# A change to a kernel

A Trainium2 kernel in raw Bass. Each change is traced through the code before it is run; then its result is given, and at the end why.

## The inputs

From the reference program:

~~~python
D_MODEL = 1024
BATCH = 1
SEQ = 512
DEPTH = 2
D_MIX = D_MODEL
RET_HEADS = 8
RET_DK = 64
RET_DV = 64
RET_CHUNK = 128
ROPE_BASE = 10000.0
NSA_HEADS = 8
NSA_KV_HEADS = 2
NSA_GROUP = NSA_HEADS // NSA_KV_HEADS
NSA_DH = 64
CMP_BLOCK = 32
CMP_STRIDE = 16
CMP_HIDDEN = 4 * NSA_DH
SLC_BLOCK = 64
SLC_TOPN = 16
WINDOW = 512
Q_BLOCK = 128
D_FF = 2816
CONV_WIDTH = 3
RMS_EPS = 1e-6
SEL_FORCE = 1e3
NEG_INF = -1e30
IN_SPLITS = (RET_HEADS * RET_DK, RET_HEADS * RET_DK, RET_HEADS * RET_DV, RET_HEADS * RET_DV, NSA_HEADS * NSA_DH, 6 * NSA_KV_HEADS * NSA_DH, 3 * NSA_HEADS)
IN_COLS = 2 * RET_HEADS * RET_DK + 2 * RET_HEADS * RET_DV + NSA_HEADS * NSA_DH + 6 * NSA_KV_HEADS * NSA_DH + 3 * NSA_HEADS
kernel_name = 'hybrid_retnet_nsa_convffn_sandwich'
_drawn_inputs = setup_inputs
def setup_inputs(seed: int = 0) -> dict:
    key = jax.random.key(seed)
    ks = jax.random.split(key, 24)
    nrm = lambda k, shape, s: jax.random.normal(k, shape, jnp.float32) * s
    gain = lambda k: 1.0 + 0.05 * jax.random.normal(k, (DEPTH, D_MODEL), jnp.float32)
    L = CMP_BLOCK * NSA_DH
    return {
        'x': nrm(ks[0], (BATCH, SEQ, D_MODEL), 1.0),
        'ln_mix_pre': gain(ks[1]),
        'ln_mix_post': gain(ks[2]),
        'ln_ffn_pre': gain(ks[3]),
        'ln_ffn_post': gain(ks[4]),
        'w_in': nrm(ks[5], (DEPTH, D_MODEL, IN_COLS), D_MODEL ** -0.5),
        'w_out': nrm(ks[6], (DEPTH, D_MIX, D_MODEL), D_MIX ** -0.5),
        'cmp_k_pos': nrm(ks[7], (DEPTH, CMP_BLOCK, NSA_DH), 0.1),
        'cmp_k_w1': nrm(ks[8], (DEPTH, L, CMP_HIDDEN), L ** -0.5),
        'cmp_k_b1': nrm(ks[9], (DEPTH, CMP_HIDDEN), 0.01),
        'cmp_k_w2': nrm(ks[10], (DEPTH, CMP_HIDDEN, NSA_DH), CMP_HIDDEN ** -0.5),
        'cmp_k_b2': nrm(ks[11], (DEPTH, NSA_DH), 0.01),
        'cmp_v_pos': nrm(ks[12], (DEPTH, CMP_BLOCK, NSA_DH), 0.1),
        'cmp_v_w1': nrm(ks[13], (DEPTH, L, CMP_HIDDEN), L ** -0.5),
        'cmp_v_b1': nrm(ks[14], (DEPTH, CMP_HIDDEN), 0.01),
        'cmp_v_w2': nrm(ks[15], (DEPTH, CMP_HIDDEN, NSA_DH), CMP_HIDDEN ** -0.5),
        'cmp_v_b2': nrm(ks[16], (DEPTH, NSA_DH), 0.01),
        'ffn_w_up': nrm(ks[17], (DEPTH, D_MODEL, 2 * D_FF), D_MODEL ** -0.5),
        'ffn_conv_w': nrm(ks[18], (DEPTH, CONV_WIDTH, 2 * D_FF), CONV_WIDTH ** -0.5),
        'ffn_conv_b': nrm(ks[19], (DEPTH, 2 * D_FF), 0.01),
        'ffn_w_down': nrm(ks[20], (DEPTH, D_FF, D_MODEL), D_FF ** -0.5),
    }
def setup_inputs(seed=0):
    import zlib
    import numpy as np
    out = dict(_drawn_inputs(seed))
    spreads = {}
    factors = {'cmp_k_pos': 6.716,
     'cmp_k_b1': 64.0,
     'cmp_k_b2': 64.0,
     'cmp_v_b1': 8.0,
     'cmp_v_b2': 4.471,
     'ffn_conv_b': 4.197}
    for name, (base, spread) in spreads.items():
        noise = np.random.default_rng([zlib.crc32(name.encode()), seed]).standard_normal(out[name].shape)
        drawn = base * np.exp(spread * noise) if base else spread * noise
        out[name] = jnp.asarray(drawn.astype(out[name].dtype))
    for name, factor in factors.items():
        out[name] = (out[name] * factor).astype(out[name].dtype)
    return out
~~~

## The kernel

This version passes the check below. Parts that the changes do not touch are left out, as marked.

~~~python
from contextlib import ExitStack
import numpy as np
import concourse.bass as bass
from concourse import mybir
F32 = mybir.dt.float32
F32R = mybir.dt.float32r
BF16 = mybir.dt.bfloat16
ACT = mybir.ActivationFunctionType
ALU = mybir.AluOpType
AXX = mybir.AxisListType.X
P = 128
DEPTH, SEQ, D = 2, 512, 1024
T = SEQ // P
KD = D // P
RH, DK = 8, 64
NH, NKV, DH = 8, 2, 64
G = NH // NKV
CB, CS = 32, 16
NC = (SEQ - CB) // CS + 1
NCP = 32
HID = 4 * DH
FF = 2816
KF = FF // P
# ... lines 24 to 29 left out
CW = 1024
RING = 4
# ... lines 32 to 40 left out
C_UP = C_WO + 8
C_DN = C_UP + 2 * KF
NCH = C_DN + KF
# ... lines 44 to 48 left out
O_DE = O_BD + P
O_ID = O_DE + 4
O_CA = O_ID + P
O_CM = O_CA + P
O_II = O_CM + T * NCP
NCONST = O_II + P // 2
# ... lines 55 to 59 left out
NPAR = Q_CV + 2 * KF * 4
# ... lines 61 to 66 left out
def build(nc, x_in, wstream, gains, pars, b2v_in, consts, x_out):
    ctx = ExitStack()
    with ctx:
        def sb(name, shape, dt=F32, stack=ctx):
            return stack.enter_context(nc.sbuf_tensor(name, shape, dt))
        sems = {}
        def sem(name, per_layer, start=0):
            s = ctx.enter_context(nc.semaphore(name))
            sems[name] = (s, per_layer, start)
            return s
        def upto(s, layer, count):
            per, start = next((n, f) for q, n, f in sems.values() if q is s)
            assert count + start > 0, s
            return layer * per + (count + start)
        const = sb("const", [P, NCONST])
# ... lines 82 to 85 left out
        act_hi = sb("act_hi", [P, KD, SEQ], F32R)
        act_lo = sb("act_lo", [P, KD, SEQ], F32R)
        raw = sb("raw", [P, RING, CW])
        w_hi = sb("w_hi", [P, RING, CW], F32R)
        w_lo = sb("w_lo", [P, RING, CW], F32R)
# ... lines 91 to 112 left out
        VS = sb("VS", [P, T, 2 * NKV, 2 * DH], F32R)
# ... lines 114 to 138 left out
            zs = sb("zs", [P, 16, 2, NKV * NCP], F32R, ret)
            hraw = sb("hraw", [P, HID], F32, ret)
            hid = sb("hid", [P, 2, 2, NKV * NCP], F32, ret)
        with ExitStack() as att:
            pt_h = sb("pt_h", [P, 2, G * P], F32R, att)
            pt_l = sb("pt_l", [P, 2, G * P], F32R, att)
            E = sb("E", [P, EB, G, SEQ], F32, att)
            QS = sb("QS", [P, NH, SEQ], F32R, att)
            KH = sb("KH", [P, 2 * NKV, SEQ], F32R, att)
            KL = sb("KL", [P, 2 * NKV, SEQ], F32R, att)
            o_a = sb("o_a", [DH, G * P], F32, att)
            o_f = sb("o_f", [P, 2, P], F32, att)
            cE = sb("cE", [P, T * NKV * G, NCP], F32, att)
# ... lines 152 to 157 stand in the diff
        nsin = const[:, O_NSIN:O_DM].rearrange("p (t f) -> p t f", t=T)
        dmask = const[:, O_DM:O_XI].rearrange("p (h c) -> p h c", h=RH)
        xi = const[:, O_XI:O_ZE].rearrange("p (a c) -> p a c", a=4)
        zeta = const[:, O_ZE:O_BD]
        bdiag = const[:, O_BD:O_DE]
        decay = const[:, O_DE:O_ID]
        ident = const[:, O_ID:O_CA]
        fold = const[:, O_II:NCONST]
        r32 = lambda ap: ap.bitcast(F32)
        AHEAD = 8
        raw_loaded = [sem(f"raw_loaded{s}", 16 * len(range(s, NCH, RING))) for s in range(RING)]
# ... lines 169 to 175 stand in the diff
        par_loaded = sem("par_loaded", 48)
        sq_done = sem("sq_done", 24, start=1)
        rstd_step = sem("rstd_step", 48, start=1)
        h_ready = sem("h_ready", 8, start=1)
        h_turned = sem("h_turned", 8)
        act_h = sem("act_h", 16)
        act_l = sem("act_l", 16)
        x_step = sem("x_step", 24, start=13)
        t_done = sem("t_done", 15)
        rot_step = sem("rot_step", 32, start=1)
        rv_ready = sem("rv_ready", 4)
        th_ready = sem("th_ready", 4)
# ... lines 188 to 239 left out
        oa_done = sem("oa_done", T * NKV)
        of_done = sem("of_done", 2 * T * NKV)
        oh_done = sem("oh_done", T * NKV)
        ol_done = sem("ol_done", T * NKV)
        wo_done = sem("wo_done", 6)
        cv0 = sem("cv0", 2 * KF)
        cv_step = sem("cv_step", 4 * KF, start=AHEAD)
        gelu_done = sem("gelu_done", KF)
        g_ready = sem("g_ready", KF, start=1)
        gh = sem("gh", KF)
        gl = sem("gl", KF)
        dn_done = sem("dn_done", T - 1)
# ... lines 252 to 257 stand in the diff
        query_tile = lambda v: (T - 1 - v // NKV, v % NKV)
        ITEMS = []
        UNIT_ITEMS = []
        for n, (i, g, b) in enumerate(UNITS):
            at = len(ITEMS)
            ITEMS += [(n, n // 2, j) for j in range(i + 1)]
            if b == 1:
                ITEMS.append((None, n // 2, 0))
            UNIT_ITEMS.append(range(at, len(ITEMS)))
        assert len(ITEMS) == NI
        FIRST_OF_V = {v: min(k for k, it in enumerate(ITEMS) if it[1] == v) for v in range(T * NKV)}
        LAST_OF_V = {v: max(k for k, it in enumerate(ITEMS) if it[1] == v) for v in range(T * NKV)}
        last_turn = lambda n: max(k for k, it in enumerate(ITEMS) if it[0] == n)
        E_AT, E_AFTER, last_user, slot, room = [], [], {}, -1, 0
        for n, (i, g, b) in enumerate(UNITS):
            width = P * (i + 1)
            if room < width or 2 * width > SEQ:
                slot, room, after = (slot + 1) % EB, SEQ, last_user.get((slot + 1) % EB)
            E_AT.append((slot, SEQ - room))
# ... lines 277 to 302 left out
        for what in MID_NORMS:
            RS_MID[what], SQ_MID[what] = rs, sq
            rs, sq = (rs + 3, sq + 2) if what[0] == "post" else (rs + 2, sq + 1)
        def slot_free(eng, s, layer, c):
            before = c - RING if c >= RING else max(range(c, NCH, RING)) - NCH
            eng.wait_ge(s, layer * NCH + (before + 1 + RING))
        def chunk_used(eng, layer, c):
            eng.wait_ge(w_used, layer * NCH + (c + 1 + RING))
        def tile_done(eng, layer, done, block_no, t, last_chunk):
            if t < T - 1:
                eng.wait_ge(done, upto(done, layer, (T - 1) * block_no + t + 1))
            else:
                chunk_used(eng, layer, last_chunk)
# ... lines 316 to 325 stand in the diff
                    sp.dma_start(raw[:, s, :], wstream[layer, c]).then_inc(raw_loaded[s], 16)
                else:
                    sp.wait_ge(lo_ready, layer * NCH + quad * RING + (s + 1))
                    sp.dma_start(raw[:, s, :], wstream[layer, quad * RING + s]).then_inc(raw_loaded[s], 16)
            with sp.Fori(0, DEPTH) as l:
                for c in range(RING):
                    load(l, c, c)
                sp.wait_ge(x_step, upto(x_step, l, 0))
                sp.dma_start(par[:], pars[l]).then_inc(par_loaded, 16)
                sp.dma_start(b2v[:], b2v_in[l, 0:1, :].broadcast_to([NCP, DH])).then_inc(par_loaded, 16)
                sp.dma_start(g_rest[:].rearrange("p a d -> p (a d)"),
                             gains[l, 1:2, :].broadcast_to([P, 3 * D])).then_inc(par_loaded, 16)
                with sp.Fori(1, C_UP // RING) as quad:
                    for s in range(RING):
                        load(l, None, s, quad)
                sp.wait_ge(h_ready, upto(h_ready, l, 4))
                sp.dma_start(g_mix_pre[:], gains[l + 1, 0:1, 0:D].broadcast_to([P, D]))\
                    .then_inc(mixpre_loaded, 16)
                with sp.Fori(C_UP // RING, NCH // RING) as quad:
# ... lines 345 to 348 left out
            for t in range(T):
                sp.wait_ge(x_step, upto(x_step, DEPTH - 1, 12 + 3 * (t + 1)))
                sp.dma_start(x_out[t * P:(t + 1) * P, :], x[:, t, :]).then_inc(stored, 16)
            sp.wait_ge(stored, 16 * T)
            sp.wait_ge(mixpre_loaded, 16 * (DEPTH + 1))
        @block.gpsimd
        def _(pool):
# ... lines 356 to 362 left out
            def split_lo(layer, c):
                s = c % RING
                pool.wait_ge(hi_ready, upto(hi_ready, layer, c + 1))
                slot_free(pool, w_used, layer, c)
                nc.gpsimd.tensor_tensor(w_lo[:, s, :], raw[:, s, :], r32(w_hi[:, s, :]), ALU.subtract)\
                    .then_inc(lo_ready, 1)
            def split_lo_quad(layer, quad):
                for s in range(RING):
                    pool.wait_ge(hi_ready, layer * NCH + quad * RING + (s + 1))
                    pool.wait_ge(w_used, layer * NCH + quad * RING + (s + 1))
                    nc.gpsimd.tensor_tensor(w_lo[:, s, :], raw[:, s, :], r32(w_hi[:, s, :]),
# ... lines 374 to 389 left out
            with pool.Fori(0, DEPTH) as l:
# ... lines 391 to 393 left out
                with pool.Fori(1, C_F0 // RING) as quad:
# ... lines 395 to 406 left out
                def scale(n, p):
                    i = UNITS[n][0]
                    slot, col = E_AT[n]
                    heads = slice(2 * p, 2 * p + 2)
# ... lines 411 to 420 left out
                def out_rest(v):
                    i, g = query_tile(v)
                    dst = (slice(None), slice(4 + 2 * g, 6 + 2 * g), slice(i * P, (i + 1) * P))
                    pool.wait_ge(oh_done, upto(oh_done, l, v + 1))
                    nc.gpsimd.tensor_tensor(act_lo[dst], o_f[:], r32(act_hi[dst]), ALU.subtract).then_inc(ol_done, 1)
# ... lines 426 to 445 left out
                with pool.Fori(C_UP // RING + 1, NCH // RING) as quad:
# ... lines 447 to 452 left out
        def _(act):
            def hi(layer, c):
                s = c % RING
                act.wait_ge(raw_loaded[s], upto(raw_loaded[s], layer, 16 * (c // RING + 1)))
                slot_free(act, w_used, layer, c)
                nc.scalar.activation(w_hi[:, s, :], raw[:, s, :], ACT.Copy).then_inc(hi_ready, 1)
            def hi_quad(layer, quad, s):
                act.wait_ge(raw_loaded[s], layer * sems[f"raw_loaded{s}"][1] + quad * 16 + 16)
                act.wait_ge(w_used, layer * NCH + quad * RING + (s + 1))
                nc.scalar.activation(w_hi[:, s, :], raw[:, s, :], ACT.Copy).then_inc(hi_ready, 1)
            def square_pre(layer, t, sq):
                act.wait_ge(sq_done, upto(sq_done, layer, sq))
                nc.scalar.activation(junk[:], x[:, t, :], ACT.Square, scale=D ** -0.5,
                                     accum_out=sq_sum[:, sq:sq + 1]).then_inc(sq_done, 1)
            def square_post(layer, t, sq):
                for half in range(2):
                    act.wait_ge(sq_done, upto(sq_done, layer, sq + half))
                    nc.scalar.activation(junk[:, 0:512], bank[:, t + 4 * half, :], ACT.Square, scale=D ** -0.5,
                                         accum_out=sq_sum[:, sq + half:sq + half + 1]).then_inc(sq_done, 1)
            def act_halves(layer, n, t):
                act.wait_ge(h_turned, upto(h_turned, layer, n + 1))
                for k2 in range(2):
                    nc.scalar.activation(act_hi[:, 4 * k2:4 * k2 + 4, t * P:(t + 1) * P],
# ... lines 476 to 484 stand in the diff
                    if t:
                        act_halves(l, t - 1, t - 1)
                act_halves(l, T - 1, T - 1)
                for blk in range(5):
                    for c in range(4 * blk + 4, 4 * blk + 8):
                        hi(l, c)
                    if blk == 2:
                        for t in range(T):
                            tile_done(act, l, t_done, 2, t, 11)
                            nc.scalar.activation(rv[:, t, :], bank[:, 4 + t, :], ACT.Copy).then_inc(rv_ready, 1)
                    if blk == 3:
                        for t in range(T):
# ... lines 497 to 500 left out
                    if blk == 4:
                        for t in range(T):
                            tile_done(act, l, t_done, 4, t, 19)
                            nc.scalar.activation(
                                VS[:, t, :, 0:DH], bank[:, 4 + t, 0:4 * DH].rearrange("p (a d) -> p a d", a=4),
                                ACT.Copy).then_inc(vg_act, 1)
                            nc.scalar.activation(gate[:, t, :], bank[:, 4 + t, 4 * DH:NTV], ACT.Tanh, scale=0.5)\
                                .then_inc(vg_act, 1)
                def turned_copies(n):
                    for m, dst in ((0, qT), (1, kT)):
# ... lines 511 to 513 left out
                        nc.scalar.activation(dst[:].rearrange("p a c -> p (a c)"), bank[:, 2 + m, :], ACT.Copy)\
# ... lines 515 to 520 left out
                def z_round(s):
# ... lines 522 to 524 left out
                    nc.scalar.activation(zs[:, :, 0, :], zf[:].rearrange("p m g c -> p m (g c)"), ACT.Copy)\
# ... lines 526 to 551 left out
                for half in range(2):
                    nc.scalar.activation(KcH[half * DH:(half + 1) * DH, :], kcf[:], ACT.Copy).then_inc(kc_h, 1)
                act.wait_ge(vc_f, upto(vc_f, l, 1))
                nc.scalar.activation(VcS[:, :, 0:DH], vcf[:], ACT.Copy).then_inc(vc_h, 1)
                act.wait_ge(y_step, upto(y_step, l, 8))
                for f in range(2):
                    hi(l, C_F2 + f + 2)
                    chunk_used(act, l, C_F2 + f)
                    for g in range(NKV):
                        for half in range(2):
                            nc.scalar.activation(KH[half * DH:(half + 1) * DH, 2 * f + g, :],
                                                 bank[g * DH:(g + 1) * DH, 2 + f, :], ACT.Copy).then_inc(k_h, 1)
# ... lines 564 to 575 left out
                for f in range(4):
                    hi(l, C_F2 + f + 4)
                    chunk_used(act, l, C_F2 + 2 + f)
                    for m in range(2):
                        nc.scalar.activation(QS[m * DH:(m + 1) * DH, 2 * f + m, :],
                                             bank[m * DH:(m + 1) * DH, Q_BANK[f], :], ACT.Copy).then_inc(q_h, 1)
# ... lines 582 to 585 left out
                for n in range(T):
                    act.wait_ge(y_turned, upto(y_turned, l, n + 1))
                    nc.scalar.activation(act_hi[:, 0:4, n * P:(n + 1) * P],
                                         bank[:, Y_BANK[n], :].rearrange("p (k c) -> p k c", k=4),
                                         ACT.Copy).then_inc(y_h, 1)
                def p_round(k):
                    rows = NCP if ITEMS[k][0] is None else P
# ... lines 593 to 595 left out
                    nc.scalar.activation(pt_h[0:rows, k % 2, :], bank[0:rows, 3 + k % 3, :], ACT.Copy)\
                        .then_inc(pth, 1)
                def out_first(v):
# ... lines 599 to 601 left out
                    nc.scalar.activation(o_a[:], bank[0:DH, 6 + v % 2, :], ACT.Copy).then_inc(oa_done, 1)
                def out_round(v):
                    i, g = query_tile(v)
                    act.wait_ge(of_done, upto(of_done, l, 2 * v + 2))
                    nc.scalar.activation(act_hi[:, 4 + 2 * g:6 + 2 * g, i * P:(i + 1) * P], o_f[:], ACT.Copy)\
# ... lines 607 to 629 left out
                        square_pre(l, t, SQ_MID[what, t])
                    else:
                        act_halves(l, 4 + t, t)
                hi(l, C_UP + 3)
                def conv_first(it, p, s):
                    act.wait_ge(w_used, l * NCH + it * RING + (C_UP + 2 * p + s + 1 + RING))
                    act.wait_ge(g_ready, l * KF + it * 2 + 1)
                    col = it * 2 + (s * KF + p)
                    w2 = par[:, Q_CV:Q_CV + 8 * KF].rearrange("p (n q) -> p n q", q=4)
                    nc.scalar.activation(cv[:, p, s, :], bank[:, 2 * p + s, :], ACT.Identity,
                                         bias=w2[:, bass.ds(col, 1), 3], scale=w2[:, bass.ds(col, 1), 2])\
                        .then_inc(cv0, 1)
                def gelu(it, p):
# ... lines 643 to 661 stand in the diff
                    tile_done(act, l, dn_done, 0, t, NCH - 1)
                    square_post(l, t, SQ_POST2(t))
        @block.vector
        def _(dve):
            def minus(out, a, b):
                return nc.vector.tensor_tensor(out, a, b, ALU.subtract)
            def normalise(layer, n, t, gain, rs, col):
                if n % 4 >= 2:
                    dve.wait_ge(h_turned, upto(h_turned, layer, n - 1))
                dve.wait_ge(rstd_step, upto(rstd_step, layer, rs + 2))
                nc.vector.scalar_tensor_tensor(out=h[:, t % 2, :], in0=x[:, t, :], scalar=rstd[:, col:col + 1],
                                               in1=gain, op0=ALU.mult, op1=ALU.mult).then_inc(h_ready, 1)
            def act_rests(layer, n, t):
                for k2 in range(2):
                    dve.wait_ge(act_h, upto(act_h, layer, 2 * n + k2 + 1))
                    minus(act_lo[:, 4 * k2:4 * k2 + 4, t * P:(t + 1) * P],
                          bank[:, t + 4 * k2, :].rearrange("p (k c) -> p k c", k=4),
                          r32(act_hi[:, 4 * k2:4 * k2 + 4, t * P:(t + 1) * P])).then_inc(act_l, 1)
            def add_branch(layer, base, t, gain, rs, col):
                dve.wait_ge(x_step, upto(x_step, layer, base))
                dve.wait_ge(rstd_step, upto(rstd_step, layer, rs + 3))
                for half in range(2):
                    cols = slice(512 * half, 512 * half + 512)
                    nc.vector.scalar_tensor_tensor(out=mix[:, cols], in0=bank[:, t + 4 * half, :],
                                                   scalar=rstd[:, col:col + 1], in1=gain[:, cols],
                                                   op0=ALU.mult, op1=ALU.mult).then_inc(x_step, 1)
                dve.wait_ge(x_step, upto(x_step, layer, base + 2))
                nc.vector.tensor_tensor(x[:, t, :], x[:, t, :], mix[:], ALU.add).then_inc(x_step, 1)
            dve.sem_inc(cv_step, AHEAD)
# ... lines 691 to 697 stand in the diff
            with dve.Fori(0, DEPTH) as l:
                dve.wait_ge(mixpre_loaded, upto(mixpre_loaded, l, 16))
                for t in range(T):
                    normalise(l, t, t, g_mix_pre[:], RS_PRE1(t), 4 * t)
# ... lines 702 to 707 stand in the diff
                    tmp = rtmp[:].rearrange("p (h a f) -> p h a f", h=RH, a=2)
                    wide = lambda tab: tab[:, t, :].unsqueeze(1).broadcast_to([P, RH, DK // 2])
                    tile_done(dve, l, t_done, m, t, 4 * m + 3)
                    nc.vector.tensor_tensor(
                        dst[:, t, :].rearrange("p (h f) -> p h f", f=DK // 2),
                        bank[:, b, :].rearrange("p (h f) -> p h f", f=DK // 2),
                        cos[:, t, :].unsqueeze(1).broadcast_to([P, 2 * RH, DK // 2]), ALU.mult)\
                        .then_inc(rot_step, 1)
                    dve.wait_ge(rot_step, upto(rot_step, l, at))
                    nc.vector.tensor_tensor(tmp[:, :, 0, :], src[:, :, 1, :], wide(nsin), ALU.mult)\
                        .then_inc(rot_step, 1)
                    nc.vector.tensor_tensor(tmp[:, :, 1, :], src[:, :, 0, :], wide(sin), ALU.mult)\
# ... lines 720 to 730 left out
                for t in range(T):
                    dve.wait_ge(vg_act, upto(vg_act, l, 2 * t + 2))
                    minus(VS[:, t, :, DH:2 * DH], bank[:, 4 + t, 0:4 * DH].rearrange("p (a d) -> p a d", a=4),
                          r32(VS[:, t, :, 0:DH])).then_inc(vg_dve, 1)
# ... lines 735 to 792 left out
                def z_build(s):
# ... lines 794 to 798 left out
                    for half in range(2):
                        rows = slice(half * DH, (half + 1) * DH)
                        for g in range(NKV):
                            src = bank[g * DH:(g + 1) * DH, s, :].rearrange("p (c m a) -> p m a c", m=8, a=2)
                            for m8 in range(2):
                                pos = par[rows, Q_POS + 16 * s + 8 * m8:Q_POS + 16 * s + 8 * m8 + 8]
                                nc.vector.tensor_tensor(
                                    zf[rows, 8 * m8:8 * m8 + 8, g, 0:NC], src[:, :, half, m8:m8 + NC],
                                    pos.unsqueeze(2).broadcast_to([DH, 8, NC]), ALU.add).then_inc(z_step, 1)
                def z_rest(s):
                    dve.wait_ge(z_step, upto(z_step, l, 1 + 8 * (s + 1)))
                    dve.wait_ge(z_h, upto(z_h, l, s + 1))
                    minus(zs[:, :, 1, :], zf[:].rearrange("p m g c -> p m (g c)"), r32(zs[:, :, 0, :])).then_inc(z_l, 1)
# ... lines 812 to 840 left out
                for half in range(2):
                    minus(KcL[half * DH:(half + 1) * DH, :], kcf[:], r32(KcH[0:DH, :])).then_inc(kc_l, 1)
                dve.wait_ge(vc_h, upto(vc_h, l, 1))
                minus(VcS[:, :, DH:2 * DH], vcf[:], r32(VcS[:, :, 0:DH])).then_inc(vc_l, 1)
                l = nc.snap(l, engines=[mybir.EngineType.DVE], donate=False)
                for f in range(2):
                    for g in range(NKV):
                        for half in range(2):
                            if g + half == 0:
                                dve.wait_ge(k_h, upto(k_h, l, 4 * (f + 1)))
                            rows = slice(half * DH, (half + 1) * DH)
                            minus(KL[rows, 2 * f + g, :], bank[g * DH:(g + 1) * DH, 2 + f, :],
                                  r32(KH[rows, 2 * f + g, :])).then_inc(k_l, 1)
# ... lines 854 to 870 left out
                for f in range(4):
                    for m in range(2):
                        if m == 0:
                            dve.wait_ge(q_h, upto(q_h, l, 2 * (f + 1)))
                        minus(QS[(1 - m) * DH:(2 - m) * DH, 2 * f + m, :], bank[m * DH:(m + 1) * DH, Q_BANK[f], :],
                              r32(QS[m * DH:(m + 1) * DH, 2 * f + m, :])).then_inc(q_l, 1)
# ... lines 877 to 883 left out
                def y_rest(n):
                    dve.wait_ge(y_h, upto(y_h, l, n + 1))
                    minus(act_lo[:, 0:4, n * P:(n + 1) * P], bank[:, Y_BANK[n], :].rearrange("p (k c) -> p k c", k=4),
                          r32(act_hi[:, 0:4, n * P:(n + 1) * P])).then_inc(y_l, 1)
                for n in range(T):
                    y_rest(n)
                def p_rest(k):
                    rows = NCP if ITEMS[k][0] is None else P
                    dve.wait_ge(pth, upto(pth, l, k + 1))
                    minus(pt_l[0:rows, k % 2, :], bank[0:rows, 3 + k % 3, :], r32(pt_h[0:rows, k % 2, :]))\
# ... lines 894 to 915 left out
                for a in range(2):
                    last = nc.vector.tensor_tensor(
                        cE[:, a * 16:a * 16 + 16, :], bank[:, 6 + a, :].rearrange("p (r c) -> p r c", c=NCP),
                        c_stat[:, a * 16:a * 16 + 16].unsqueeze(2).broadcast_to([P, 16, NCP]), ALU.subtract)
                last.then_inc(c_step, 1)
# ... lines 921 to 937 left out
                    if k < NI:
                        p_rest(k)
                    for z in heads_at(k):
                        maxima(z)
                    if k - 3 in LAST_OF_V.values():
                        out_sum(ITEMS[k - 3][1])
                for what, t in DVE_MID:
                    if what == "post":
                        add_branch(l, 3 * t, t, g_rest[:, 0, :], RS_MID[what, t], 4 * t + 1)
                    elif what == "pre":
                        dve.wait_ge(x_step, upto(x_step, l, 3 * t + 3))
                        normalise(l, 4 + t, t, g_rest[:, 1, :], RS_MID[what, t], 4 * t + 2)
# ... lines 950 to 956 stand in the diff
                            y = cv[:, p, s, :]
                            u = bank[:, 2 * p + s, :]
                            dve.wait_ge(cv0, l * (2 * KF) + it * 4 + (2 * p + s + 1))
                            nc.vector.scalar_tensor_tensor(
                                out=y[:, 1:SEQ], in0=u[:, 0:SEQ - 1], scalar=taps[:, bass.ds(col, 1), 1],
                                in1=y[:, 1:SEQ], op0=ALU.mult, op1=ALU.add).then_inc(cv_step, 1)
                            dve.wait_ge(cv_step, l * (4 * KF) + it * 8 + (4 * p + 2 * s + 1 + AHEAD))
                            nc.vector.scalar_tensor_tensor(
                                out=y[:, 2:SEQ], in0=u[:, 0:SEQ - 2], scalar=taps[:, bass.ds(col, 1), 0],
                                in1=y[:, 2:SEQ], op0=ALU.mult, op1=ALU.add).then_inc(cv_step, 1)
                        dve.wait_ge(cv_step, l * (4 * KF) + it * 8 + (4 * p + 4 + AHEAD))
# ... lines 968 to 976 stand in the diff
        def _(pe):
            mm = nc.tensor.matmul
            def arrived(layer, c):
                pe.wait_ge(lo_ready, upto(lo_ready, layer, c + 1))
            def passes(a, b):
                return ((a[0], b[0]), (a[0], b[1]), (a[1], b[0]))
            def turn_h(layer, n, t):
                pe.wait_ge(h_ready, upto(h_ready, layer, n + 1))
                for k in range(KD):
                    last = nc.tensor.transpose(bank[:, t + 4 * (k // 4), (k % 4) * P:(k % 4 + 1) * P],
                                               h[:, t % 2, k * P:(k + 1) * P], ident)
                last.then_inc(h_turned, 1)
            def token_block(layer, first, width, b0, done, before, by_tile=False, turn=None):
                order = [(c, t) for t in range(T) for c in range(4)] if by_tile else \
                        [(c, t) for c in range(4) for t in range(T)]
                for c, t in order:
# ... lines 993 to 996 left out
                    for kk in range(2):
                        k = 2 * c + kk
                        s = (first + c) % RING
                        cols = slice(kk * width, (kk + 1) * width)
                        rows = (act_hi[:, k, t * P:(t + 1) * P], act_lo[:, k, t * P:(t + 1) * P])
                        w = (w_hi[:, s, cols], w_lo[:, s, cols])
                        for n, (a, b) in enumerate(passes(rows, w)):
                            last = mm(bank[:, b0 + t, 0:width], a, b, start=(k == 0 and n == 0),
                                      stop=(k == KD - 1 and n == 2))
                    if t == T - 1:
                        last.then_inc(w_used, 1)
                    elif c == 3:
                        last.then_inc(done, 1)
            def feature_tile(layer, c, b):
                s = c % RING
                arrived(layer, c)
                for k in range(KD):
                    cols = slice(k * P, (k + 1) * P)
                    for n, (a, v) in enumerate(passes((w_hi[:, s, cols], w_lo[:, s, cols]),
                                                      (act_hi[:, k, :], act_lo[:, k, :]))):
# ... lines 1017 to 1023 stand in the diff
                    pe.wait_ge(x_step, upto(x_step, l, 3 * (t + 1) - 12))
                    turn_h(l, t, t)
                turn_pre1(0)
                def before_t(blk):
                    def f(c, t):
                        if c:
                            return
                        if blk == 0:
                            pe.wait_ge(act_l, upto(act_l, l, 2 * t + 2))
                        if blk == 1:
                            pe.wait_ge(act_l, upto(act_l, l, 8))
                        if blk == 2:
                            pe.wait_ge(rot_step, upto(rot_step, l, 4 * t + 3))
# ... lines 1037 to 1046 left out
                def turn_qk(n):
# ... lines 1048 to 1053 left out
                    for m, src in ((0, qr), (1, kr)):
                        for a in range(4):
                            last = nc.tensor.transpose(bank[:, 2 + m, a * P:(a + 1) * P],
                                                       src[:, n, a * P:(a + 1) * P], ident)
                        last.then_inc(qk_turned, 1)
                def scores(n):
# ... lines 1060 to 1064 left out
                    for hd in range(RH):
                        rows = slice((hd % 2) * DK, (hd % 2 + 1) * DK)
                        last = mm(bank[:, 4 + hd % 2, (hd // 2) * P:(hd // 2 + 1) * P],
                                  kT[rows, hd // 2, :], qT[rows, hd // 2, :], start=True, stop=True)
                        if hd >= RH - 2:
                            last.then_inc(st_done, 1)
                def ret_out(n):
                    if n:
                        pe.wait_ge(state_step, upto(state_step, l, 3 * n - 2))
                    if n < T - 1:
                        pe.wait_ge(vz_ready, upto(vz_ready, l, n + 1))
                        for a in range(4):
                            last = mm(bank[:, 7, a * P:(a + 1) * P], kr[:, n, a * P:(a + 1) * P],
                                      vz[:, a * P:(a + 1) * P], start=True, stop=True)
                        last.then_inc(kv_done, 1)
# ... lines 1080 to 1084 left out
                    for a in range(4):
                        if n:
                            mm(bank[:, 6, a * P:(a + 1) * P], qxT[:, a, :], state[:, a, :], start=True,
                               stop=False, skip_group_check=True)
                        for m in range(2):
                            hd = 2 * a + m
                            last = mm(bank[:, 6, hd * DK:(hd + 1) * DK], stm[:, hd, :],
                                      rv[:, n, hd * DK:(hd + 1) * DK], start=(n == 0), stop=True,
                                      skip_group_check=True)
                    last.then_inc(ro_done, 1)
                def first_layer(s, c):
# ... lines 1096 to 1101 left out
                    for kk in range(4):
                        k = 4 * j + kk
                        cols = slice(kk * HID, (kk + 1) * HID)
                        z = zs[:, k].rearrange("p a c -> p (a c)")
                        mm(bank[:, s, 0:HID], z, w_hi[:, c % RING, cols], start=(k == 0), stop=False)
                        last = mm(bank[:, s, 0:HID], z, w_lo[:, c % RING, cols], start=False, stop=(k == 15))
                    last.then_inc(w_used, 1)
                def turn_hidden(s):
                    pe.wait_ge(hraw_ready, upto(hraw_ready, l, s + 1))
                    for m in range(2):
                        last = mm(bank[:, s, HID + m * 64:HID + (m + 1) * 64], hraw[:, m * P:(m + 1) * P], fold,
                                  start=True, stop=True)
                    last.then_inc(hid_turned, 1)
# ... lines 1115 to 1130 left out
                def second_layer():
                    pe.wait_ge(hid_ready, upto(hid_ready, l, 4))
                    w2 = par[:, Q_W2:Q_B2K].rearrange("p (s m d) -> p s m d", s=2, m=2)
                    for m in range(2):
                        last = mm(bank[0:DH, 0, KC_AT:KC_AT + NKV * NCP], w2[:, 0, m, :], hid[:, 0, m, :],
                                  start=(m == 0), stop=(m == 1))
                    last.then_inc(kc_done, 1)
                    for g in range(NKV):
                        for m in range(2):
                            last = mm(bank[0:NCP, 1, KC_AT + g * DH:KC_AT + (g + 1) * DH],
                                      hid[:, 1, m, g * NCP:(g + 1) * NCP], w2[:, 1, m, :],
                                      start=(m == 0), stop=(m == 1))
                    last.then_inc(vc_done, 1)
                def head_scores(z):
# ... lines 1145 to 1156 left out
                    mm(bank[:, z % 3, P * i:P * (i + 1)], ident_b[:], causal_b[:], start=True, stop=False,
                       skip_group_check=True)
                    mm(dst, q, KH[:, 2 * b + g, 0:P * (i + 1)], start=False, stop=False, skip_group_check=True)
                    mm(dst, q, KL[:, 2 * b + g, 0:P * (i + 1)], start=False, stop=True,
                       skip_group_check=True).then_inc(s_done, 1)
                def compressed_scores(f):
                    if f == 0:
                        pe.wait_ge(kc_l, upto(kc_l, l, 2))
                        pe.wait_ge(y_step, upto(y_step, l, 7))
                        for a in range(2):
                            mask = cmask_b[:, 2 * a * NCP:(2 * a + 2) * NCP].rearrange("p (t c) -> p t c", t=2)
                            mm(bank[:, 6 + a, :], ident_b[:], mask.unsqueeze(2).broadcast_to([P, 2, NH, NCP]),
                               start=True, stop=False, skip_group_check=True)
                    pe.wait_ge(q_l, upto(q_l, l, 2 * (f + 1)))
                    for t in range(T):
                        for hd in (2 * f, 2 * f + 1):
# ... lines 1173 to 1175 left out
                            for m, key in enumerate((KcH, KcL)):
                                last = mm(bank[:, 6 + t // 2, at:at + NCP], q, key[:, g * NCP:(g + 1) * NCP],
                                          start=False, stop=(m == 1), skip_group_check=True)
                        if f == 3 and t % 2:
                            last.then_inc(cs_done, 1)
# ... lines 1181 to 1199 left out
                for n in range(T):
# ... lines 1201 to 1204 left out
                    for a in range(4):
                        last = nc.tensor.transpose(bank[:, Y_BANK[n], a * P:(a + 1) * P],
                                                   qr[:, n, a * P:(a + 1) * P], ident)
                    last.then_inc(y_turned, 1)
                compressed_scores(3)
                def turn_p(k):
# ... lines 1211 to 1215 left out
                    if n is None:
                        pe.wait_ge(c_step, upto(c_step, l, 9))
                        for r in range(G):
                            last = nc.tensor.transpose(bank[0:NCP, 3 + k % 3, r * P:(r + 1) * P],
                                                       cE[:, query_tile(v)[0] * NH + v % NKV * G + r, :], ident)
                    else:
                        for r in range(G):
                            if j == 0:
                                pe.wait_ge(p_scaled, upto(p_scaled, l, G * n + r + 1))
                            last = nc.tensor.transpose(bank[:, 3 + k % 3, r * P:(r + 1) * P],
                                                       E[:, E_AT[n][0], r, E_AT[n][1] + j * P:E_AT[n][1] + (j + 1) * P], ident)
                    last.then_inc(pt_done, 1)
                def product(k):
# ... lines 1229 to 1236 left out
                    if n is None:
                        pe.wait_ge(vc_l, upto(vc_l, l, 1))
                        g = v % NKV
                        w, rows = VcS[:, g, :], NCP
                    else:
                        i, g, b = UNITS[n]
                        w, rows = VS[:, j, 2 * b + g, :], P
                    pe.wait_ge(ptl, upto(ptl, l, k + 1))
                    mm(o, w, pt_h[0:rows, k % 2, :], start=first, stop=False)
                    mm(o, w, pt_l[0:rows, k % 2, :], start=False, stop=(k == LAST_OF_V[v])).then_inc(pv_done, 1)
# ... lines 1247 to 1254 left out
                for half in range(2):
                    def before(c, t, half=half):
                        if half == 0 and t == 0 and c == 0:
                            pe.wait_ge(e_done, upto(e_done, l, G * NU))
                            pe.wait_ge(ptl, upto(ptl, l, NI))
                        if half == 0 and t == 0 and c == 2:
# ... lines 1261 to 1265 left out
                    token_block(l, C_WO + 4 * half, 512, 4 * half, wo_done, before, by_tile=(half == 1),
                                turn=turn_done if half else None)
# ... lines 1268 to 1270 left out
                def up_tile(s, first, end):
                    for k in range(KD):
                        cols = slice(k * P, (k + 1) * P)
                        for n, (a, v) in enumerate(passes((w_hi[:, s, cols], w_lo[:, s, cols]),
                                                          (act_hi[:, k, first:end], act_lo[:, k, first:end]))):
                            last = mm(bank[:, s, first:end], a, v, start=(k == 0 and n == 0),
                                      stop=(k == KD - 1 and n == 2))
                    return last
                early = SEQ - P
                turn_next(1)
                turn_next(2)
                pe.wait_ge(act_l, upto(act_l, l, 14))
                for s in range(3):
                    arrived(l, C_UP + s)
                    up_tile(s, 0, early)
                    if s == 1:
                        turn_next(3)
                pe.wait_ge(act_l, upto(act_l, l, 16))
                for s in range(3):
                    up_tile(s, early, SEQ).then_inc(w_used, 1)
                arrived(l, C_UP + 3)
                up_tile(3, 0, SEQ).then_inc(w_used, 1)
                with pe.Fori(1, KF // 2) as it:
                    for s in range(RING):
# ... lines 1295 to 1314 stand in the diff
                        last.then_inc(dn_done, 1)
def _constants():
    f = np.float32
    out = np.zeros((P, NCONST), f)
    inv = f(1.0) / f(10000.0) ** np.linspace(0.0, 1.0, DK // 2, dtype=f)
    ang = (np.arange(SEQ, dtype=f)[:, None] * inv[None, :]).astype(f)
    tab = lambda a: a.astype(f).reshape(T, P, DK // 2).transpose(1, 0, 2).reshape(P, -1)
    out[:, O_COS:O_SIN], out[:, O_SIN:O_NSIN], out[:, O_NSIN:O_DM] = tab(np.cos(ang)), tab(np.sin(ang)), tab(-np.sin(ang))
    log_g = np.log(f(1.0) - f(2.0) ** (f(-5.0) - np.arange(RH, dtype=f))).astype(f)
    i = np.arange(P, dtype=f)
    diff = i[None, :] - i[:, None]
    scale = f(DK ** -0.5)
    dm = np.where(diff >= 0, np.exp(np.maximum(diff, 0)[None] * log_g[:, None, None]), 0).astype(f)
# ... lines 1328 to 1333 left out
    out[:, O_DE:O_ID] = np.repeat(np.exp(P * log_g).astype(f).reshape(4, 2), DK, axis=1).T
    out[:, O_ID:O_CA] = np.eye(P, dtype=f)
    out[:, O_CA:O_CM] = np.where(np.arange(P)[None, :] <= np.arange(P)[:, None], 0, NEG)
    tok = np.arange(SEQ).reshape(T, P).T[:, :, None]
# ... lines 1338 to 1341 left out
def _stream(w_in, w_out, kw1, vw1, w_up, w_down):
# ... lines 1343 to 1346 left out
    def feature(c, w):
        st[:, c] = w.reshape(DEPTH, KD, P, P).transpose(0, 2, 1, 3).reshape(DEPTH, P, CW)
# ... lines 1349 to 1362 left out
    for half in range(2):
        token(C_WO + 4 * half, w_out[:, :, half * 512:(half + 1) * 512])
    for n in range(KF):
        feature(C_UP + 2 * n, w_up[:, :, n * P:(n + 1) * P])
        feature(C_UP + 2 * n + 1, w_up[:, :, FF + n * P:FF + (n + 1) * P])
    st[:, C_DN:] = w_down.reshape(DEPTH, KF, P, D)
    return st
def _parameters(kpos, vpos, kb1, vb1, kw2, vw2, kb2, conv_w, conv_b):
    out = np.zeros((DEPTH, P, NPAR), np.float32)
    for s, pos in enumerate((kpos, vpos)):
        out[:, :, Q_POS + 16 * s:Q_POS + 16 * s + 16] = pos.reshape(DEPTH, 16, P).transpose(0, 2, 1)
    for s, b in enumerate((kb1, vb1)):
        out[:, :, Q_B1 + 2 * s:Q_B1 + 2 * s + 2] = b.reshape(DEPTH, 2, P).transpose(0, 2, 1)
    for s, w in enumerate((kw2, vw2)):
# ... lines 1377 to 1379 left out
    out[:, :, Q_CV:] = taps.reshape(DEPTH, 4, 2 * KF, P).transpose(0, 3, 2, 1).reshape(DEPTH, P, -1)
    return out
def kernel(x, ln_mix_pre, ln_mix_post, ln_ffn_pre, ln_ffn_post, w_in, w_out, cmp_k_pos, cmp_k_w1, cmp_k_b1,
# ... lines 1383 to 1391 left out
    arrays = {
        "x_in": a(x).reshape(SEQ, D),
# ... lines 1394 to 1398 left out
        "consts": _constants(),
# ... lines 1400 to 1403 left out
    x_out = nc.dram_tensor("x_out", (SEQ, D), F32, kind="ExternalOutput").ap()
    build(nc, **args, x_out=x_out)
    r = run_bass_kernel_spmd(nc, [arrays], core_ids=[0])
    return r.results[0]["x_out"].reshape(1, SEQ, D)
~~~

## The check

Each version is built for the chip and then run in the instruction-level simulator with its race detector on. The run must end, and the outputs must be finite and agree with the reference within bounds. A version can fail by a data race, a semaphore race, a deadlock, NaN or inf, wrong values, a read of memory that it has not written, or a refusal by the build. The simulator fills memory that was never written with NaN and refuses most reads of bytes that still belong to an earlier tile.

## Change 1, to the kernel above

~~~diff
--- before.py
+++ after.py
@@ -152,6 +152,8 @@
         with ExitStack() as ffn:
             gff = sb("gff", [P, KF, SEQ], F32, ffn)
             cv = sb("cv", [P, 2, 2, SEQ], F32, ffn)
+            g_hi = sb("g_hi", [P, 2, SEQ], F32R, ffn)
+            g_lo = sb("g_lo", [P, 2, SEQ], F32R, ffn)
         bank = ctx.enter_context(nc.psum_tensor("bank", [P, 8, 512], F32))
         cos = const[:, O_COS:O_SIN].rearrange("p (t f) -> p t f", t=T)
         sin = const[:, O_SIN:O_NSIN].rearrange("p (t f) -> p t f", t=T)
@@ -169,7 +171,9 @@
         hi_ready = sem("hi_ready", NCH)
         lo_ready = sem("lo_ready", NCH, start=RING)
         w_used = sem("w_used", NCH, start=RING)
-        const_loaded = sem("const_loaded", 0)
+        x_loaded = sem("x_loaded", 0)
+        masks_loaded = sem("masks_loaded", 0)
+        tables_loaded = sem("tables_loaded", 0)
         const_cast = sem("const_cast", 0)
         half_set = sem("half_set", 0)
         mixpre_loaded = sem("mixpre_loaded", 16)
@@ -252,6 +256,8 @@
         stored = sem("stored", 0)
         Y_BANK = (5, 3, 4, 5)
         KC_AT = HID + 2 * NKV * NCP
+        ff_hi = lambda k: g_hi[:, k, :] if k < 2 else act_hi[:, (k - 2) % KD, :]
+        ff_lo = lambda k: g_lo[:, k, :] if k < 2 else act_lo[:, (k - 2) % KD, :]
         Q_BANK = (4, 5, 3, 4)
         EARLY_HEADS = {1: (0, 1), 2: (2, 3, 4), 3: (5, 6, 7)}
         UNITS = [(i, g, b) for i in reversed(range(T)) for g in range(NKV) for b in range(2)]
@@ -316,10 +322,12 @@
         block = ctx.enter_context(nc.Block())
         @block.sync
         def _(sp):
-            sp.dma_start(const[:], consts).then_inc(const_loaded, 16)
-            for t in range(T):
-                sp.dma_start(x[:, t, :], x_in[t * P:(t + 1) * P, :]).then_inc(const_loaded, 16)
+            sp.dma_start(x[:, 0, :], x_in[0:P, :]).then_inc(x_loaded, 16)
             sp.dma_start(g_mix_pre[:], gains[0, 0:1, 0:D].broadcast_to([P, D])).then_inc(mixpre_loaded, 16)
+            sp.dma_start(const[:, O_ID:NCONST], consts[:, O_ID:NCONST]).then_inc(masks_loaded, 16)
+            for t in range(1, T):
+                sp.dma_start(x[:, t, :], x_in[t * P:(t + 1) * P, :]).then_inc(x_loaded, 16)
+            sp.dma_start(const[:, 0:O_ID], consts[:, 0:O_ID]).then_inc(tables_loaded, 16)
             def load(layer, c, s, quad=None):
                 if quad is None:
                     slot_free(sp, lo_ready, layer, c)
@@ -476,9 +484,9 @@
                                          bank[:, t + 4 * k2, :].rearrange("p (k c) -> p k c", k=4),
                                          ACT.Copy).then_inc(act_h, 1)
             act.sem_inc(sq_done, 1)
-            act.wait_ge(const_loaded, 16 * (1 + T))
             with act.Fori(0, DEPTH) as l:
                 for t in range(T):
+                    act.wait_ge(x_loaded, 16 * (t + 1))
                     act.wait_ge(x_step, upto(x_step, l, 3 * (t + 1) - 12))
                     square_pre(l, t, SQ_PRE1(t))
                     hi(l, t)
@@ -643,19 +651,23 @@
                     act.wait_ge(cv_step, l * (4 * KF) + it * 8 + (4 * p + 2 + AHEAD))
                     nc.scalar.activation(cv[:, p, 0, :], cv[:, p, 0, :], ACT.Gelu_apprx_tanh)\
                         .then_inc(gelu_done, 1)
-                with act.Fori(0, KF // 2) as it:
+                def ff_round(k):
+                    act.wait_ge(g_ready, upto(g_ready, l, k + 1))
+                    nc.scalar.activation(ff_hi(k), gff[:, k, :], ACT.Copy).then_inc(gh, 1)
+                def conv_step(it):
                     for p in range(2):
                         for s in range(2):
                             conv_first(it, p, s)
                             hi_quad(l, it + (C_UP // RING + 1), 2 * p + s)
                         gelu(it, p)
-                for k in range(KF):
-                    if k >= KD:
-                        act.wait_ge(w_used, upto(w_used, l, C_DN + k - KD + 1))
-                    else:
-                        act.wait_ge(w_used, upto(w_used, l, C_DN))
-                    act.wait_ge(g_ready, upto(g_ready, l, k + 1))
-                    nc.scalar.activation(act_hi[:, k % KD, :], gff[:, k, :], ACT.Copy).then_inc(gh, 1)
+                with act.Fori(0, KF // 2 - 1) as it:
+                    conv_step(it)
+                ff_round(0)
+                ff_round(1)
+                conv_step(KF // 2 - 1)
+                for k in range(2, KF):
+                    act.wait_ge(w_used, upto(w_used, l, C_DN + max(k - 1 - KD, 0)))
+                    ff_round(k)
                     if C_DN + k + RING - 3 < NCH and k >= 3:
                         hi(l, C_DN + k + RING - 3)
                 for t in range(T):
@@ -691,7 +703,7 @@
             for s in (rot_step, h_ready, g_ready):
                 dve.sem_inc(s, 1)
             dve.sem_inc(x_step, 13)
-            dve.wait_ge(const_loaded, 16 * (1 + T))
+            dve.wait_ge(masks_loaded, 16)
             nc.vector.tensor_copy(ident_b[:], ident).then_inc(const_cast, 1)
             nc.vector.tensor_copy(causal_b[:], const[:, O_CA:O_CM]).then_inc(const_cast, 1)
             nc.vector.tensor_copy(cmask_b[:], const[:, O_CM:O_II]).then_inc(const_cast, 1)
@@ -702,6 +714,7 @@
                     if t:
                         act_rests(l, t - 1, t - 1)
                 act_rests(l, T - 1, T - 1)
+                dve.wait_ge(tables_loaded, 16)
                 def rotate(m, dst, t, b):
                     at = 16 * m + 4 * t
                     src = bank[:, b, :].rearrange("p (h a f) -> p h a f", h=RH, a=2)
@@ -950,7 +963,10 @@
                     else:
                         act_rests(l, 4 + t, t)
                 taps = par[:, Q_CV:Q_CV + 8 * KF].rearrange("p (n q) -> p n q", q=4)
-                with dve.Fori(0, KF // 2) as it:
+                def ff_rest(k):
+                    dve.wait_ge(gh, upto(gh, l, k + 1))
+                    minus(ff_lo(k), gff[:, k, :], r32(ff_hi(k))).then_inc(gl, 1)
+                def conv_step(it):
                     for p in range(2):
                         for s in range(2):
                             col = it * 2 + (s * KF + p)
@@ -968,9 +984,13 @@
                         dve.wait_ge(gelu_done, l * KF + it * 2 + (p + 1))
                         nc.vector.tensor_tensor(gff[:, bass.ds(it * 2 + p, 1), :].rearrange("p a c -> p (a c)"),
                                                 cv[:, p, 0, :], cv[:, p, 1, :], ALU.mult).then_inc(g_ready, 1)
-                for k in range(KF):
-                    dve.wait_ge(gh, upto(gh, l, k + 1))
-                    minus(act_lo[:, k % KD, :], gff[:, k, :], r32(act_hi[:, k % KD, :])).then_inc(gl, 1)
+                with dve.Fori(0, KF // 2 - 1) as it:
+                    conv_step(it)
+                ff_rest(0)
+                ff_rest(1)
+                conv_step(KF // 2 - 1)
+                for k in range(2, KF):
+                    ff_rest(k)
                 for t in range(T):
                     add_branch(l, 12 + 3 * t, t, g_rest[:, 2, :], RS_POST2(t), 4 * t + 3)
         @block.tensor
@@ -1017,7 +1037,7 @@
                         last = mm(bank[:, b, :], a, v, start=(k == 0 and n == 0), stop=(k == KD - 1 and n == 2))
                 last.then_inc(w_used, 1)
             pe.sem_inc(w_used, RING)
-            pe.wait_ge(const_loaded, 16 * (1 + T))
+            pe.wait_ge(masks_loaded, 16)
             pe.wait_ge(const_cast, 3)
             with pe.Fori(0, DEPTH) as l:
                 def turn_pre1(t):
@@ -1295,20 +1315,30 @@
                         pe.wait_ge(lo_ready, l * NCH + it * RING + (C_UP + s + 1 + RING))
                         pe.wait_ge(cv_step, l * (4 * KF) + it * 8 + (2 * s + 2))
                         up_tile(s, 0, SEQ).then_inc(w_used, 1)
-                pe.wait_ge(cv_step, upto(cv_step, l, 4 * KF))
-                head = [(k, t) for k in range(KF - RING) for t in range(T)]
-                tail = [(k, t) for t in range(T) for k in range(KF - RING, KF)]
-                for k, t in head + tail:
+                def down(k, t, half):
                     s = (C_DN + k) % RING
                     if t == 0:
                         arrived(l, C_DN + k)
                         pe.wait_ge(gl, upto(gl, l, k + 1))
-                    rows = (act_hi[:, k % KD, t * P:(t + 1) * P], act_lo[:, k % KD, t * P:(t + 1) * P])
-                    for half in range(2):
-                        cols = slice(512 * half, 512 * half + 512)
-                        for n, (a, b) in enumerate(passes(rows, (w_hi[:, s, cols], w_lo[:, s, cols]))):
-                            last = mm(bank[:, t + 4 * half, :], a, b, start=(k == 0 and n == 0),
-                                      stop=(k == KF - 1 and n == 2))
+                    rows = (ff_hi(k)[:, t * P:(t + 1) * P], ff_lo(k)[:, t * P:(t + 1) * P])
+                    cols = slice(512 * half, 512 * half + 512)
+                    for n, (a, b) in enumerate(passes(rows, (w_hi[:, s, cols], w_lo[:, s, cols]))):
+                        last = mm(bank[:, t + 4 * half, :], a, b, start=(k == 0 and n == 0),
+                                  stop=(k == KF - 1 and n == 2))
+                    return last
+                for k in range(2):
+                    for t in range(T):
+                        down(k, t, 1)
+                pe.wait_ge(cv_step, upto(cv_step, l, 4 * KF))
+                for k in range(2):
+                    for t in range(T):
+                        last = down(k, t, 0)
+                    last.then_inc(w_used, 1)
+                head = [(k, t) for k in range(2, KF - RING) for t in range(T)]
+                tail = [(k, t) for t in range(T) for k in range(KF - RING, KF)]
+                for k, t in head + tail:
+                    down(k, t, 0)
+                    last = down(k, t, 1)
                     if t == T - 1:
                         last.then_inc(w_used, 1)
                     elif k == KF - 1:
~~~

### Trace

1. Hunks in diff order.
- SBUF: `g_hi`, `g_lo`, each [P, 2, SEQ] F32R, join `gff` and `cv` on the `ffn` stack.
- Semaphores: `const_loaded` becomes `x_loaded`, `masks_loaded`, `tables_loaded`.
- `ff_hi`, `ff_lo`: k < 2 maps to the new buffers, otherwise to `act_hi/act_lo[(k-2) % 8]`.
- SP: x tile 0, gains, masks, x tiles 1..3, then tables.
- ACT prologue: one total wait becomes `16 * (t + 1)` per tile.
- ACT FFN: ten looped conv steps, rounds 0 and 1, the eleventh conv step, rounds 2..21.
- DVE: masks wait, tables wait before `rotate`, and the same FFN split.
- PE: masks wait; chunks 0 and 1 go to banks 4..7 first, then to banks 0..3 after `cv_step`.

2. Space. `ffn` is 22*2048 + 8192 + 8192 = 61440 bytes. The `att` tensors printed, without E, are 4096+4096+16384+8192+8192+2048+1024+4096 = 48128. E adds 8192 per EB. EB is not printed; with two or more slots `att` is larger, so the peak does not grow. With one slot the growth is at most 5120 bytes. The full total cannot be formed, and nothing printed points at a shortage.

3. Constants. `O_ID:NCONST` covers the identity, causal mask, compressed mask and fold. `0:O_ID` covers cos, sin, dmask, xi, zeta, bdiag and decay. The two DMAs are disjoint and together cover all of it. DVE casts read from `O_CA` and `O_CM` after `wait_ge(masks_loaded, 16)`, the only DMA on that semaphore. PE transposes read `ident` after the same wait. `rotate` reads the tables after `wait_ge(tables_loaded, 16)`, also a single DMA. Other table reads stand in lines left out. This part closes for the printed readers.

4. x loading. SP issues `x[:, 0, :]` with `.then_inc(x_loaded, 16)`, and then, without waiting, tiles 1, 2 and 3 on the same semaphore. ACT runs `act.wait_ge(x_loaded, 16 * (t + 1))` and then `square_pre`, which reads `x[:, t, :]`. The values are 16, 32, 48, 64. Can 16 be reached without all of tile 0? Each DMA covers 128 partitions, hence 16 engines, each adding 1 when its own share lands. If fifteen engines finish tile 0 and one of those also finishes its share of tile 1, the count is 16 while one share of tile 0 is missing. The Trainium skill's DMA page describes exactly this: two DMAs in flight sharing a semaphore let a wait for 16·(k+1) pass early, with completion not FIFO per issuing engine.

5. Does another wait order these? For t = 0 the next wait is `x_step` at `3 - 12 + 13 = 4`, met by DVE's initial `sem_inc(x_step, 13)`. It says nothing about DMA. `sq_done` starts from ACT's own increment. SP has no wait between tile 0 and tile 1; the gains and masks DMAs between them are only issued. Waits at 32 and 48 have the same gap; only 64 needs every increment. The removed line waited for `16 * (1 + T)`, the whole total, so it had no such ambiguity. `raw_loaded{s}` has one semaphore per slot, and a second gains load waits for `h_ready` first. The x waits stay open.

6. ACT rounds. Passes 0..9 end at `g_ready` for k = 19. `ff_round(0)` waits for l*22+2, already produced in pass 0. ACT then runs `conv_step(10)`; its `conv_first` needs `g_ready` l*22+21, given by DVE pass 9. DVE's `ff_rest(0)` needs `gh` 1, which ACT gives after pass 9's gelu, and that in turn does not need DVE's `ff_rest`. No cycle here.

7. Weights for the early down tiles. `hi_quad` in pass 10 uses quad C_UP/4 + 11, that is, chunks C_DN..C_DN+3. Its `w_used` waits name up chunks C_UP+40+s, released by PE's pass 10 before any `down`. PE then waits `arrived` and `gl` k+1; both are fed. `down(k, t, 1)` writes banks 4..7, while `conv_step` reads banks 0..3. The earlier readers of banks 4..7, `act_rests`, are covered by `act_l` 16 before the up tiles. `down(k, t, 0)` starts after `cv_step` reaches 4*KF, when every conv read is done. Each bank gets `start` at k = 0, n = 0 only. Closed.

8. Reuse of `act_hi`. `ff_round(2)` waits for C_DN, so all up tiles have read the old contents. Round 10 writes `act_hi[0]`, last read by down chunk 2, and would need `w_used` at C_DN+3. The printed wait gives `max(10 - 1 - 8, 0)` = 1, two short. Is this a race? At k = 9 ACT has run `hi(l, C_DN + 10)`, whose `slot_free` demands C_DN+6+1 = C_DN+7 completed. That exceeds C_DN+3. In general the preceding `hi` requires C_DN+k-3 against a need of C_DN+k-7. At k = 21 the last `hi`, run at k = 20, still gives C_DN+18 against C_DN+14. DVE's write of `act_lo` follows `gh`. The suspicion closes.

9. Progress of the tail. ACT at k = 3 waits for down chunk 0 through `hi(C_DN+4)`. PE needs only `gl` 1 and the end of DVE's conv pass 10 for that. At k = 5 it waits for chunk 2, for which `gh` 3 has been posted. `w_used` is incremented once for chunks 0 and 1, once per head chunk and once per tail chunk: 22 in all, in order. The semaphore on the half-0 matmul also covers half 1, since matmuls complete in program order.

10. `g_hi` and `g_lo` across layers. PE's last reads are in chunks 0 and 1. ACT, through its later `slot_free` waits, and Pool, through `hi_ready` of the last chunk, both follow those reads before the next layer. DVE follows through `dn_done`. Reads of `g_hi` by DVE precede `gl`. The overlay closes.

11. Weighing. The FFN rearrangement holds, including the short `w_used` bound. The fault met first is in the prologue: `act.wait_ge(x_loaded, 16 * (t + 1))` with four DMAs in flight on one semaphore, so the wait for 16 can be met by different sets of increments. The stale read of x is its consequence on some schedules, while the ambiguous wait is present on all of them. The forecast is a semaphore race on `x_loaded`. The remaining doubt is whether the checker treats DMAs of one queue as completing in order.

Verdict before the run: it fails with a semaphore race (chance of passing: 27 in 100).

### Result

The version failed with a semaphore race.

~~~text
SemaphoreRace: Activation (I-8245) waits for semaphore $107 x_loaded >= 16, which can be met by SP (I-52) (incremented it to 16) and also by SP (I-57) (incremented it to 64): on hardware the wait may pass after either.
~~~

## Trying a fix

Steps 4 and 5 found it: `x_loaded` >= 16 is the wait at t = 0, I-52 the tile 0 load, I-57 the last tile's. A repair must give each tile its own count, as `raw_loaded` does per slot. `masks_loaded` and `tables_loaded` carry one DMA each.

~~~diff
--- before.py
+++ after.py
@@ -172,5 +172,5 @@
         lo_ready = sem("lo_ready", NCH, start=RING)
         w_used = sem("w_used", NCH, start=RING)
-        x_loaded = sem("x_loaded", 0)
+        x_loaded = [sem(f"x_loaded{t}", 0) for t in range(T)]
         masks_loaded = sem("masks_loaded", 0)
         tables_loaded = sem("tables_loaded", 0)
@@ -323,9 +323,9 @@
         @block.sync
         def _(sp):
-            sp.dma_start(x[:, 0, :], x_in[0:P, :]).then_inc(x_loaded, 16)
+            sp.dma_start(x[:, 0, :], x_in[0:P, :]).then_inc(x_loaded[0], 16)
             sp.dma_start(g_mix_pre[:], gains[0, 0:1, 0:D].broadcast_to([P, D])).then_inc(mixpre_loaded, 16)
             sp.dma_start(const[:, O_ID:NCONST], consts[:, O_ID:NCONST]).then_inc(masks_loaded, 16)
             for t in range(1, T):
-                sp.dma_start(x[:, t, :], x_in[t * P:(t + 1) * P, :]).then_inc(x_loaded, 16)
+                sp.dma_start(x[:, t, :], x_in[t * P:(t + 1) * P, :]).then_inc(x_loaded[t], 16)
             sp.dma_start(const[:, 0:O_ID], consts[:, 0:O_ID]).then_inc(tables_loaded, 16)
             def load(layer, c, s, quad=None):
@@ -487,5 +487,5 @@
             with act.Fori(0, DEPTH) as l:
                 for t in range(T):
-                    act.wait_ge(x_loaded, 16 * (t + 1))
+                    act.wait_ge(x_loaded[t], 16)
                     act.wait_ge(x_step, upto(x_step, l, 3 * (t + 1) - 12))
                     square_pre(l, t, SQ_PRE1(t))
~~~

Each `x_loaded[t]` receives 16 from one DMA only, so its wait at 16 means that tile `t` has landed, and in the second layer the wait is already met. Three more semaphores are taken; the first one was number 107 and the printed names suggest room below 256. The remaining risk is a fault hidden until now: a left-out reader of the tables, or the FFN rearrangement, whose waits the trace found to hold. Chance of passing: 82 in 100.

The patched version passed the check.

The run confirms that one count per tile satisfies the check; the patched version was not run on a chip. The patch cures the fault: each `x_loaded[t]` reaches 16 through its own load alone. It adds no wait and keeps the staged loads and the FFN rearrangement, at the price of three semaphores. Separate counts are not the only repair, although the text above says that one must give each tile its own: SP could instead wait for each tile's full count before it issues the next tile's load.

## Why change 1 failed

The deciding rule comes from the Trainium skill's page on DMA: SDMA engines finish independently, completion is not FIFO per issuing engine, and two in-flight DMAs on one semaphore can satisfy a wait early.

The removed `wait_ge(const_loaded, 16 * (1 + T))` asked for 80, the sum of all five DMAs on that semaphore, so sharing was safe there. A chip would be exposed to stale x data as well (not run).

The trace in hindsight. The forecast before the first run was right. Steps 4 and 5 decided it. One detail of step 9 is false: chunk 0 is released only after the half-1 products of chunks 0 and 1 have both been issued, so PE needs `gl` 2 and the arrival of chunk C_DN+1 as well, not `gl` 1 only. ACT runs `ff_round(1)` and DVE runs `ff_rest(1)` before pass 10, and the `hi_quad` calls of pass 10 cast chunk C_DN+1 before ACT reaches k = 3, so the conclusion of step 9 stands. Step 7 is loose in its order: `act_l` 16 is waited for after the first parts of the first three up tiles, which write banks 0 to 2, but still before any `down`.

The message settles the doubt left in step 11: the checker does not take loads from one queue as completing in order. The patched version passed with the FFN rearrangement intact, which fits the conclusions of steps 6 to 10, including the bound in step 8 that is two short but covered by `slot_free`.

Step 3 said that other table reads were left out. Steps 7 and 10 also lean on Pool lines that are partly left out, and step 2 could not form the full space total; the pass showed no fault there.

To carry over. When one wait for a total is split into staged waits so that work can start earlier, check whether several DMAs in flight share the semaphore: a threshold below their full sum does not identify which load landed, so loads that stay in flight together but are waited for at different stages need a semaphore for each stage.
